# A change to a kernel

A Trainium2 kernel in Tile. Each change is traced through the code before it is run; then its result is given, and at the end why.

## The inputs

From the reference program:

~~~python
D_MODEL = 2048
BATCH = 1
SEQ = 256
DEPTH = 2
EXPAND = 2
D_INNER = EXPAND * D_MODEL
N_MIXERS = 2
N_GLA = (DEPTH + 1) // 2
N_RET = DEPTH // 2
EPS = 1e-6
GLA_HEADS = 4
GLA_DK = D_MODEL // 2
GLA_HEAD_K = GLA_DK // GLA_HEADS
GLA_HEAD_V = D_INNER // GLA_HEADS
GLA_GATE_RANK = 16
GLA_GATE_TEMP = 16.0
GLA_CHUNK = 64
RET_HEADS = 8
RET_DK = D_MODEL
RET_HEAD_K = RET_DK // RET_HEADS
RET_HEAD_V = D_INNER // RET_HEADS
RET_CHUNK = 64
ROPE_BASE = 10000.0
kernel_name = "hybrid_gla_retnet_trunk"
_drawn_inputs = setup_inputs
def setup_inputs(seed: int = 0) -> dict:
    key = jax.random.key(seed)
    ks = jax.random.split(key, 16)
    nrm = lambda k, shape, fan_in: jax.random.normal(k, shape, jnp.float32) * fan_in ** -0.5
    x = jax.random.normal(ks[0], (BATCH, SEQ, D_MODEL), jnp.float32)
    offsets = jax.random.randint(ks[1], (BATCH, 1), 0, 1024, dtype=jnp.int32)
    positions = offsets + jnp.arange(SEQ, dtype=jnp.int32)[None, :]
    gla_in = 2 * GLA_DK + 2 * D_INNER
    ret_in = 2 * RET_DK + 2 * D_INNER
    return {
        "x": x,
        "positions": positions,
        "gla_norm": 1.0 + 0.02 * jax.random.normal(ks[2], (N_GLA, D_MODEL), jnp.float32),
        "gla_w_in": nrm(ks[3], (N_GLA, D_MODEL, gla_in), D_MODEL),
        "gla_w_a1": nrm(ks[4], (N_GLA, D_MODEL, GLA_GATE_RANK), D_MODEL),
        "gla_w_a2": nrm(ks[5], (N_GLA, GLA_GATE_RANK, GLA_DK), GLA_GATE_RANK),
        "gla_b_a": 0.1 * jax.random.normal(ks[6], (N_GLA, GLA_DK), jnp.float32),
        "gla_head_g": 1.0 + 0.02 * jax.random.normal(ks[7], (N_GLA, D_INNER), jnp.float32),
        "gla_w_out": nrm(ks[8], (N_GLA, D_INNER, D_MODEL), D_INNER),
        "ret_norm": 1.0 + 0.02 * jax.random.normal(ks[9], (N_RET, D_MODEL), jnp.float32),
        "ret_w_in": nrm(ks[10], (N_RET, D_MODEL, ret_in), D_MODEL),
        "ret_gn_g": 1.0 + 0.02 * jax.random.normal(ks[11], (N_RET, D_INNER), jnp.float32),
        "ret_gn_b": 0.02 * jax.random.normal(ks[12], (N_RET, D_INNER), jnp.float32),
        "ret_w_out": nrm(ks[13], (N_RET, D_INNER, D_MODEL), D_INNER),
        "final_norm": 1.0 + 0.02 * jax.random.normal(ks[14], (D_MODEL,), jnp.float32),
    }
def setup_inputs(seed=0):
    import zlib
    import numpy as np
    out = dict(_drawn_inputs(seed))
    spreads = {}
    factors = {'gla_head_g': 4.294,
     'ret_norm': 2.983,
     'ret_gn_g': 6.26,
     'ret_gn_b': 6.318,
     'final_norm': 2.78}
    for name, (base, spread) in spreads.items():
        noise = np.random.default_rng([zlib.crc32(name.encode()), seed]).standard_normal(out[name].shape)
        drawn = base * np.exp(spread * noise) if base else spread * noise
        out[name] = __import__('jax').numpy.asarray(drawn.astype(out[name].dtype))
    for name, factor in factors.items():
        out[name] = (out[name] * factor).astype(out[name].dtype)
    return out
~~~

## The kernel

This version passes the check below. Parts that the changes do not touch are left out, as marked.

~~~python
from collections import deque
from contextlib import ExitStack
import numpy as np
import concourse.bass as bass
import concourse.tile as tile
from concourse import mybir
from concourse._compat import with_exitstack
F32 = mybir.dt.float32
F32R = mybir.dt.float32r
BF16 = mybir.dt.bfloat16
I32 = mybir.dt.int32
AF = mybir.ActivationFunctionType
ALU = mybir.AluOpType
P = 128
SEQ = 256
D = 2048
EPS = 1e-6
NKT = D // P
GW = 512
SUB = 2
NSUB = NKT // SUB
QK = 4
LOOK = 3
DMA_LOOK = 6
NRAW = 8
GLA_H, RET_H, HK = 4, 8, 256
LEVELS = [1, 2, 4, 8, 16, 32, 64]
SCALE = 1.0 / 16.0
TWO_PI = 2.0 * np.pi
def _two_pi_pieces(count):
    whole = 6283185307179586476925286766559005768394
    unit = 10**39
    out, taken = [], 0
    for i in range(count):
        shift = 5 + 8 * i
        upto = whole * 2**shift // unit
        out.append(float(upto - taken * 2**8 if i else upto) / 2.0**shift)
        taken = upto
    return out
MAGIC = 1.5 * 2.0**23
PI_F32 = float(np.nextafter(np.float32(np.pi), np.float32(0)))
S_GN, S_HG, S_RN, S_BA, S_IF = 0, 16, 48, 64, 72
S_N = 73
S_HEAD = 16
WARM = 10
SPARE = {"lc": ("ao", "rqk", "rv", "rg", "ro"), "qk": ("ao", "ro")}
def _spare(load):
    return [NRAW + n for n, kinds in enumerate(SPARE.values()) if load[0][0] in kinds]
def _plan():
    loads, subs = [], []
    def load(gid, j):
        loads.append((gid, j))
        return len(loads) - 1
    def use(c, pre=None, post=()):
        subs.append((c, pre, post))
    def plain(gid, js=range(NSUB)):
        for j in js:
            use(load(gid, j))
    def pair(g, v, q=None, order=None):
        order = (order or UNIT).split()
        x = [load(g, 0), load(g, 1)] if order[0] == "P1" else []
        z = []
        later = max(("P3", "P6"), key=order.index)
        for n, tok in enumerate(order):
            kind, i = tok[0], tok[1:]
            if kind in "qvg":
                plain({"q": q, "v": v, "g": g}[kind], [int(i)])
            elif tok == "z":
                z += [load(v, 2), load(v, 3)]
            elif tok == "P2":
                plain(g, [2, 3])
            else:
                if tok == "P1" and not x:
                    x += [load(g, 0), load(g, 1)]
                for j in range(2):
                    post = []
                    if tok == later:
                        post.append((z[j], (v, j)))
                    if tok == "P1":
                        post.append((x[j], (v, j)))
                    if tok == "P6":
                        post.append((x[j], (g, 2 + j)))
                    use(z[j] if tok in ("P3", "P7") else x[j], z[j] if tok == "P6" else None, post)
    def out_cols_of(name, half, cut, joint):
        for c in (0, 2):
            cols = [(name, half, c + n) for n in range(2)]
            if joint[c // 2]:
                pair(cols[1], cols[0])
                continue
            late = [range(NSUB)] if c or not cut else [range(cut), range(cut, NSUB)]
            for js in late:
                for x in cols:
                    plain(x, js)
    for half in range(2):
        for h in (2 * half, 2 * half + 1):
            plain(("aqk", h))
            for g in (2 * h, 2 * h + 1):
                if g in JOINT["a"]:
                    pair(("ag", g), ("av", g))
                else:
                    plain(("av", g))
# ... lines 102 to 119 left out
    for i, (c, pre, post) in enumerate(subs):
        last[c] = i
        if pre is not None:
            last[pre] = max(last.get(pre, i), i)
    free = [-1 - n for n in range(NRAW)] + [-1] * len(SPARE)
    buf = []
    for c in range(len(loads)):
        b = min([*range(NRAW), *_spare(loads[c])], key=lambda n: free[n])
        buf.append(b)
        free[b] = last[c]
    return loads, subs, places, last, buf
UNIT = "P1 v4 z P3 v5 P5 v6 P6 P2 v7 P7 g4 g5 P8 g6 g7"
MIXED = "q0 q1 P1 q2 q3 q4 z P5 q5 P6 q6 q7 P2 P3 v4 v5 v6 P7 v7 g4 g5 P8 g6 g7"
WHOLE = " ".join(f"q{j}" for j in range(NSUB)) + " " + UNIT
def ret_order(h):
    return MIXED if h % 4 else WHOLE
CUT = 6
HEAD = 4
EARLY = 2
JOINT = {
    "a": (5, 7),
    ("ao", 0): (True, True),
    ("ao", 1): (False, True),
    ("ro", 0): (False, True),
    ("ro", 1): (False, False),
}
# ... lines 146 to 164 left out
):
    nc = tc.nc
    pool = lambda name, bufs, **kw: ctx.enter_context(tc.tile_pool(name=name, bufs=bufs, **kw))
    one = pool("one", 1)
    rs_p = pool("rs", 1)
# ... lines 170 to 172 left out
    v_p = pool("v", 2)
# ... lines 174 to 185 left out
    keep = tc.keep_in_program_order
    def const(shape, name, dtype=F32):
        return one.tile(shape, dtype, tag=name, name=name)
# ... lines 189 to 194 left out
    cur = {}
    last0 = len(subs) - (NSUB - HEAD)
    def acc(n, name, shape=(P, GW), which=None):
        out = []
        for i in range(n):
            k = slots[0] if which is None else which[i]
            if which is None:
                slots.rotate(-1)
            out.append(acc_p.tile(list(shape), F32, tag=f"acc{k}", name=f"{name}{i}"))
        return out
    def block(key):
        return w_all[places[key]].rearrange("p (k n) -> p k n", n=GW)
    def emit_raw(parts=1):
        c = emitted["raw"]
        if bufs[c] < NRAW:
            t = raw_p.tile([P, SUB, GW], F32, tag=f"raw{bufs[c]}", name=f"raw{c}")
        else:
            t = t4_p.tile([P, SUB, GW], F32, tag=list(SPARE)[bufs[c] - NRAW], name=f"raw{c}", bufs=1)
        src = block(loads[c])
# ... lines 214 to 217 left out
        def load(k, n=1):
            sl = slice(k * step, (k + n) * step)
            nc.sync.dma_start(t[:, sl, :], src[:, sl, :])
# ... lines 221 to 223 left out
    def emit_raws(c):
        c = cur["load"] = max(c, cur.get("load", 0))
        while emitted["raw"] < len(loads):
            n = emitted["raw"]
            h = held.get(bufs[n])
            if n > c and (n > c + DMA_LOOK + len(_spare(loads[n])) or (h is not None and last_use[h] >= emitted["sub"])):
                break
            emit_raw()
    def split_tiles(i):
        if i < last0:
            hi = hi_p.tile([P, SUB, GW], F32R, tag="hi", name=f"hi{i}")
            lo = lo_p.tile([P, SUB, GW], F32R, tag="lo", name=f"lo{i}")
            return hi, lo
        j = i - last0
        hi = xhl[:, j * SUB : (j + 1) * SUB].rearrange("p k a t -> p k (a t)")
        return hi, t4_p.tile([P, SUB, GW], F32R, tag="t4", name=f"tail{j}")
# ... lines 240 to 243 left out
        src = raws[c]
# ... lines 245 to 268 left out
    side = deque()
    def advance(n=1):
        for _ in range(n):
            while side:
                try:
                    next(side[0])
                    break
                except StopIteration:
                    side.popleft()
    def drain_side():
        while side:
            advance()
    def next_weights():
        i = state["sub"]
        while emitted["sub"] <= min(i + LOOK, len(subs) - 1):
            emit_split(2 if emitted["sub"] == 1 else 1)
        state["sub"] += 1
        return splits.pop(i)
    def mm3(ps, lhs, kt, t, hi, lo, q, begin=0, end=NKT):
        xh = lhs[:, kt, 0, t * P : (t + 1) * P]
        xl = lhs[:, kt, 1, t * P : (t + 1) * P]
        pin = keep if begin else lambda x: x
        pin(mm(ps, xh, hi[:, q, :], start=kt == begin, stop=False))
        pin(mm(ps, xh, lo[:, q, :], start=False, stop=False))
        pin(mm(ps, xl, hi[:, q, :], start=False, stop=kt == end - 1))
    def group_x(lhs, name, hook=None, deadline=None):
        ps = acc(2, f"{name}_ps")
        steps_x(ps, lhs, range(NSUB), hook, deadline)
        return ps
    def steps_x(ps, lhs, js, hook=None, deadline=None, end=NSUB):
        for j in js:
            if j == deadline:
                drain_side()
            hi, lo = next_weights()
            for q in range(SUB):
                for t in range(2):
                    mm3(ps[t], lhs, j * SUB + q, t, hi, lo, q, end=end * SUB)
            if hook is not None:
                hook(j)
            advance()
    def step_w(rhs, ps, j, given=True, early=False):
        hi, lo = next_weights()
        last = j == NSUB - 1
        order = [(q, c) for q in range(SUB) for c in range(4)]
# ... lines 313 to 332 left out
    def group_w(rhs, name, extra=None, ps=None):
        given = ps is not None
        ps = ps or acc(4, f"{name}_ps", (P, 2, SEQ))
        for j in range(NSUB):
            step_w(rhs, ps, j, given, j < 3 and extra is not None and not given)
            if extra is not None:
                extra(j)
            advance()
        return ps
    def evac_w(ps, dst, name):
        tmp = t4_p.tile([P, 4, SEQ], F32, tag="t4", name=f"{name}_h2")
        with tc.high_priority():
            for c in range(4):
                nc.scalar.activation(tmp[:, c, :], ps[c][:, 1, :], AF.Copy)
                halves = lambda a: a.rearrange("p (z t) -> p z t", z=2)
                to = dst[:, c // 2, :].rearrange("p (z k t) -> p z k t", z=2, k=2)[:, :, c % 2, :]
                nc.vector.tensor_tensor(to, halves(ps[c][:, 0, :]), halves(tmp[:, c, :]), ALU.add)
    begun, closed = set(), set()
    def three(ps, xh, xl, hi, lo, q, stop):
        start, again = id(ps) not in begun, {"skip_group_check": id(ps) in closed}
        begun.add(id(ps))
        pin = keep if cur.get("pin") else lambda x: x
        pin(mm(ps, xh, hi[:, q, :], start=start, stop=False, **again))
        pin(mm(ps, xh, lo[:, q, :], start=False, stop=False, **again))
        pin(mm(ps, xl, hi[:, q, :], start=False, stop=stop, **again))
        if stop:
            closed.add(id(ps))
    def product(ps, left, stop=False):
        for j in range(2):
            hi, lo = next_weights()
            for q in range(SUB):
                k = j * SUB + q
                three(ps, left(k, 0), left(k, 1), hi, lo, q, stop and k == QK - 1)
    def direct(lhs, ps, j, stop=False):
        hi, lo = next_weights()
        for t in range(2):
            cols = slice(t * P, (t + 1) * P)
            for q in range(SUB):
                kt = j * SUB + q
                three(ps[t], lhs[:, kt, 0, cols], lhs[:, kt, 1, cols], hi, lo, q, stop and q == SUB - 1)
    def sums_in_rs(name):
        s = rs_p.tile([P, 4, QK, 2, P], F32R, tag="rs", name=name)
        cur["s_whole"] = s
        return lambda n: s[:, 2 * n : 2 * n + 2]
    def sums_in_v(name):
        return lambda n: v_p.tile([P, 2, QK, 2, P], F32R, tag="v", name=f"{name}{n}")
    def make_sums(lhs, name, where):
        s = cur["s"] = [None] * 4
        room = where(name)
        tt = nc.vector.tensor_tensor
        y = [t4_p.tile([P, QK, SEQ], F32, tag="t4", name=f"{name}_y{i}") for i in range(2)]
        for i in range(2):
            part = lhs[:, i * QK : (i + 1) * QK].bitcast(F32)
            tt(y[i], part[:, :, 0, :], part[:, :, 1, :], ALU.add)
        yield
        one_, two = slice(0, P), slice(P, SEQ)
        f = [t4_p.tile([P, 2, QK, P], F32, tag="t4", name=f"{name}_f{i}") for i in range(2)]
        f3, f5, f6, f7 = f[0][:, 0], f[0][:, 1], f[1][:, 0], f[1][:, 1]
        tt(f5, y[0][:, :, two], y[1][:, :, two], ALU.subtract)
        tt(f6, f5, y[0][:, :, one_], ALU.subtract)
        yield
        tt(f3, f6, y[1][:, :, one_], ALU.add)
        tt(f7, y[0][:, :, one_], y[0][:, :, two], ALU.subtract)
        yield
        for i, x in ((0, f3), (1, f5), (2, f6), (3, f7)):
            if i % 2 == 0:
                two_ = room(i // 2)
                s[i], s[i + 1] = two_[:, 0], two_[:, 1]
            keep(nc.scalar.activation(s[i][:, :, 0, :], x, AF.Copy))
            keep(tt(s[i][:, :, 1, :], x, s[i][:, :, 0, :].bitcast(F32), ALU.subtract))
            if i % 2:
                yield
    def keep_sums(name):
        kept = dram_p.tile([P, 4 * QK * 2 * P], F32R, tag=name, name=f"{name}_kept")
        keep(nc.gpsimd.dma_start(kept, cur["s_whole"].rearrange("p i k a t -> p (i k a t)")))
        cur["kept"] = kept
    def reload_sums(name):
        room = sums_in_rs(name)
        cur["s"] = [room(i // 2)[:, i % 2] for i in range(4)]
        s = cur["s_whole"]
        nc.gpsimd.dma_start(s.rearrange("p i k a t -> p (i k a t)"), cur["kept"])
    def get_resid(name):
        r = rs_p.tile([P, 2, D], F32, tag="rs", name=name)
        nc.gpsimd.dma_start(r, cur["resid_at"])
        cur["resid"] = r
    def put_resid(name):
        at = dram_p.tile([P, 2, D], F32, tag=name, name=name)
        nc.scalar.dma_start(at, cur["resid"])
        cur["resid_at"] = at
    def rsqrt(y, m, n, name):
        s = st_p.tile([P, 4, n], F32, tag="nw", name=f"{name}_nw")
        a, b = s[:, 0, :], s[:, 1, :]
        nc.vector.tensor_scalar(a.bitcast(I32), m.bitcast(I32), 1, None, ALU.logical_shift_right)
        nc.vector.tensor_scalar(b.bitcast(I32), a.bitcast(I32), -1, 0x5F3759DF, ALU.mult, ALU.add)
        for it in range(3):
            nc.vector.scalar_tensor_tensor(a, b, -0.5, m, ALU.mult, ALU.mult)
            nc.vector.tensor_tensor(a, a, b, ALU.mult)
            nc.vector.scalar_tensor_tensor(y if it == 2 else b, a, 1.5, b, ALU.add, ALU.mult)
    def split_scaled(dst, src, scale):
        nc.scalar.activation(dst[:, 0], src, AF.Copy, scale=scale)
        nc.vector.scalar_tensor_tensor(
            dst[:, 1], src, scale, dst[:, 0].bitcast(F32), ALU.mult, ALU.subtract
        )
    sm = const([P, 96], "smalls")[:, 0:S_N]
    ident = const([P, P], "ident")
    cur["resid"] = rs_p.tile([P, 2, D], F32, tag="rs", name="resid")
    xhl = const([P, NKT, 2, SEQ], "xhl", F32R)
    ogt = const([P, NKT, 2, SEQ], "ogt", F32R)
    trig = const([P, 2, SEQ], "trig")
    rr = const([P, 2, 2], "rr")
    r2_ = const([P, 2, 2], "r2")
    fin = const([P, 1, 2], "fin")
    ssum = const([P, 2, 4], "ssum")
    mask_t = gn_p.tile([P, 8, P], BF16, tag="gn", name="mask")
    pat = const([P, 512], "pat", BF16)
    warm = sg_p.tile([P, 2, GW], F32, tag="sg", name="warm")[:, 0, 0:P]
    nc.gpsimd.memset(warm, 0.0)
    warm_ps = mis_p.tile([P, GW], F32, tag="mis", name="warm_ps")
    for _ in range(WARM):
# ... lines 452 to 458 left out
    def load_xt(c):
        t = t4_p.tile([P, 4, SEQ], F32, tag="t4", name=f"xt{c}")
        xts[c] = t
        def load(lo, hi, eng=nc.sync):
            eng.dma_start(t[:, lo:hi, :], x_t[:, c * 4 + lo : c * 4 + hi, :])
        return load
    def first(*ins):
        for x in ins:
            tc.stamp_issue_order_token(x.ins, "first")
    def make_xhl(kt):
        src, g = xts[kt // 4][:, kt % 4, :], head[:, kt : kt + 1]
        if kt > 0:
            a = nc.scalar.activation(xhl[:, kt, 0], src, AF.Copy, scale=g)
        else:
            a = nc.vector.tensor_scalar(xhl[:, kt, 0], src, g, None, ALU.mult)
        b = nc.vector.scalar_tensor_tensor(
            xhl[:, kt, 1], src, g, xhl[:, kt, 0].bitcast(F32), ALU.mult, ALU.subtract
        )
        if kt < 8:
            first(a, b)
    head = v_p.tile([P, 4 * GW], F32, tag="v", name="head")[:, 0 : S_HEAD + 4 * SEQ]
    xts[0] = head[:, S_HEAD : S_HEAD + 4 * SEQ].rearrange("p (k t) -> p k t", t=SEQ)
    def load_head(eng, lo, hi):
        at = slice(lo and S_HEAD + lo * SEQ, S_HEAD + hi * SEQ)
        eng.dma_start(head[:, at], x_head[:, at])
# ... lines 484 to 493 left out
    wa1_src = t4_p.tile([P, NKT, 16], F32, tag="qk", name="wa1_src", bufs=1)
# ... lines 495 to 499 left out
    wa1 = t4_p.tile([P, NKT, 48], F32R, tag="lc", name="wa1", bufs=1)
# ... lines 501 to 503 left out
    ones_r = const([P, P], "ones_r", F32R)
    nc.gpsimd.memset(ones_r.bitcast(F32), 1.0)
    ones = const([P, 88], "ones")[:, 0:16]
    nc.gpsimd.memset(ones, 1.0)
    wa2 = []
    def token_norm(r, name, ts=slice(0, 2)):
        n = ts.stop - ts.start
        m = st_p.tile([P, n], F32, tag="m", name=f"{name}_m")
        ss = st_p.tile([P, n], F32, tag="ss", name=f"{name}_ss")
        nc.vector.tensor_reduce(ss, ssum[:, ts, :], mybir.AxisListType.X, ALU.add)
        nc.vector.tensor_scalar(m, ss, 1.0 / D, EPS, ALU.mult, ALU.add)
        rsqrt(r[:, 0, ts], m, n, name)
    def square_sum(t, c):
        junk = sg_p.tile([P, GW], F32, tag="sg", name="sqj")
        return nc.scalar.activation(
            junk, cur["resid"][:, t, c * GW : (c + 1) * GW], AF.Square, accum_out=ssum[:, t, c : c + 1]
        )
    zs = sc_p.tile([80, SEQ], F32R, tag="dm", name="zs", bufs=1)
    nc.gpsimd.memset(zs.bitcast(F32), 0.0)
    zps = mis_p.tile([48, 2, SEQ], F32, tag="mis", name="zps")
    def first_group(j):
        if j == 0:
            for kt in (2, 3):
                make_xhl(kt)
            first(
                nc.scalar.activation(wa1[:, :, 0:16], wa1_src, AF.Copy),
                nc.vector.tensor_tensor(
# ... lines 531 to 538 left out
        if j == 6:
            keep(nc.sync.dma_start(ident, ident_in))
            wr = t4_p.tile([80, 2, GW], F32, tag="t4", name="wa2_src")
# ... lines 542 to 546 left out
            for hh in range(2):
                t = gn_p.tile([80, GW], F32R, tag="gn", name=f"wa2_{hh}")
# ... lines 549 to 554 left out
        for kt in kts if j else ():
            mm(zps, wa1[:, kt, :], xhl[:, kt, :, :], start=kt == 0, stop=kt == NKT - 1)
        if 0 < j < NSUB - 1:
            for kt in (2 * j + 2, 2 * j + 3):
                make_xhl(kt)
    def gate_low_rank():
        for t in range(2):
            keep(nc.sync.dma_start(cur["resid"][:, t, :], x_n[:, t, :]))
            yield
        nc.gpsimd.dma_start(mask_t, mask_in)
        for c in range(8):
            square_sum(c // 4, c % 4)
            if c % 2:
                yield
        token_norm(rr, "n1")
        nc.vector.tensor_tensor(rr[:, 1, :], rr[:, 0, :], rr[:, 0, :], ALU.mult)
        za = t4_p.tile([16, 4, SEQ], F32, tag="t4", name="za")
        nc.scalar.activation(za[:, 0, :], zps[0:16, 1, :], AF.Copy)
        nc.scalar.activation(za[:, 1, :], zps[32:48, 0, :], AF.Copy)
        nc.vector.tensor_tensor(za[:, 2, :], zps[0:16, 0, :], za[:, 0, :], ALU.add)
        nc.vector.tensor_tensor(za[:, 2, :], za[:, 2, :], za[:, 1, :], ALU.add)
        dg = t4_p.tile([P, 2, P], F32, tag="t4", name="dg")
        for t in range(2):
            nc.vector.tensor_scalar(dg[:, t, :], ident, rr[:, 0, t : t + 1], None, ALU.mult)
        yield
        rb = mis_p.tile([16, SEQ], F32, tag="mis", name="rb")
        for t in range(2):
            mm(rb[:, t * P : (t + 1) * P], ones, dg[:, t, :], start=True, stop=True)
        zt = za[:, 3, :]
        nc.vector.tensor_tensor(zt, rb, za[:, 2, :], ALU.mult)
        nc.vector.tensor_copy(zs[0:16], zt)
        nc.vector.tensor_tensor(zs[32:48], zt, zs[0:16].bitcast(F32), ALU.subtract)
        nc.vector.tensor_copy(zs[64:80], zt)
        yield
    def v_evac(ps, r2, name):
        v = v_p.tile([P, 2, 2, GW], F32R, tag="v", name=name)
        for t in range(2):
            nc.scalar.activation(v[:, t, 0, :], ps[t], AF.Copy, scale=r2[:, t : t + 1])
            nc.vector.scalar_tensor_tensor(
                v[:, t, 1, :], ps[t], r2[:, t : t + 1], v[:, t, 0, :].bitcast(F32), ALU.mult, ALU.subtract
            )
        return v
    def g_evac(ps, r, name):
        sg = sg_p.tile([P, 2, GW], F32, tag="sg", name=name)
        for t in range(2):
            keep(nc.scalar.activation(sg[:, t, :], ps[t], AF.Silu, scale=r[:, t : t + 1]))
        return sg
    def o_mms(sc, v, ps):
        for t in range(2):
            steps = [(0, 0)] if t == 0 else [(0, 1), (1, 2)]
            for n, (s, blk) in enumerate(steps):
                ah = sc[:, 0, blk * P : (blk + 1) * P]
                al = sc[:, 1, blk * P : (blk + 1) * P]
                end = n == len(steps) - 1
                mm(ps[t], ah, v[:, s, 0, :], start=n == 0, stop=False)
                mm(ps[t], ah, v[:, s, 1, :], start=False, stop=False)
                mm(ps[t], al, v[:, s, 0, :], start=False, stop=end)
    def transpose_out(src, kt0, scale0, dst, name):
        for half in range(2):
            tp = mis_p.tile([P, 2, SEQ], F32, tag="mis", name=f"{name}_tp{half}")
# ... lines 615 to 631 left out
    def split_scores(sc32, sc):
        nc.scalar.activation(sc[:, 0, :], sc32, AF.Copy)
        nc.vector.tensor_tensor(sc[:, 1, :], sc32, sc[:, 0, :].bitcast(F32), ALU.subtract)
    def gla_decay(h, box):
        lc = t4_p.tile([P, 2, 512], F32, tag="lc", name=f"lc{h}", bufs=1)
        tot = st_p.tile([P, 4, 2], F32, tag="tot", name=f"tot{h}")
        yp = mis_p.tile([P, 2, SEQ], F32, tag="mis", name=f"y{h}")
# ... lines 639 to 642 left out
        t = t4_p.tile([P, 2, 512], F32, tag="t4", name=f"ya{h}")
# ... lines 644 to 659 left out
    def gla_scores(h, box):
# ... lines 661 to 663 left out
        ps = [lev_p.tile([P, 4, P], F32, tag="lev", name=f"lv{h}_{t}") for t in range(2)]
        diag = mis_p.tile([P, 2, P], F32, tag="mis", name=f"dg{h}")
        s32 = sc_p.tile([P, 3, P], F32, tag="s32", name=f"s32_{h}", bufs=1)
        tt = nc.vector.tensor_tensor
        def pair_mm(o, w):
            for kt in range(2):
                mm(o, w[:, 1, kt * P : (kt + 1) * P], w[:, 1, SEQ + kt * P : SEQ + (kt + 1) * P],
                   start=kt == 0, stop=kt == 1)
        qkp = t4_p.tile([P, 2, 512], F32R, tag="t4", name=f"qkp{h}")
        qk32 = t4_p.tile([P, 512], F32, tag="t4", name=f"qk32_{h}")
# ... lines 674 to 676 left out
        def diag_mm():
            for kt in range(2):
                for part in range(2):
                    src = qkp[:, part].rearrange("p (z k t) -> p z k t", z=2, k=2)[:, :, kt, :]
                    mm(diag, ones_r, src, start=kt + part == 0, stop=kt + part == 2)
        def at(a, start, *dims):
            return bass.AP(a.tensor, a.offset + start, [a.ap[0], *[list(d) for d in dims]])
        todo = [diag_mm]
        for li, B in enumerate(LEVELS):
            n = P // B
            w = t4_p.tile([P, 2, 512], F32, tag="t4", name=f"w{h}_{li}")
# ... lines 688 to 694 left out
            else:
                end = st_p.tile([P, 2, 1], F32, tag="ref", name=f"ref{h}")
# ... lines 697 to 709 left out
        w = t4_p.tile([P, 2, 512], F32, tag="t4", name=f"w{h}_x")
# ... lines 711 to 720 left out
        sc = sc_p.tile([P, 2, 384], F32R, tag="sc", name=f"sc{h}")
        m = t4_p.tile([P, 8, P], F32, tag="t4", name=f"m{h}")
# ... lines 723 to 727 left out
        for li, B in enumerate(LEVELS):
# ... lines 729 to 737 left out
    def gla_head(h):
# ... lines 739 to 742 left out
        if h > 0:
            banks = acc(2, f"gqk{h}_ps", (P, 2, SEQ))
            banks += [lev_p.tile([P, 2, SEQ], F32, tag="lev", name=f"gqk{h}_ps{c}") for c in (2, 3)]
        ps = group_w(xhl, f"gqk{h}", None if h else first_group, banks)
        drain_side()
        def scores():
            yield from gla_scores(h, hw)
        qk = t4_p.tile([P, 2, 2 * SEQ], F32, tag="qk", name=f"qk{h}", bufs=1)
# ... lines 751 to 762 left out
        sso = st_p.tile([P, 2, 2], F32, tag="sso", name=f"sso{h}")
        def o_part(gi):
            g = 2 * h + gi
            if gi == 0:
                drain_side()
            po = [mis_p.tile([P, GW], F32, tag="mis", name=f"go{g}_ps{t}") for t in range(2)]
            o_mms(hw["sc"], vs[gi], po)
            o = o_p.tile([P, 2, GW], F32, tag="o", name=f"go{g}")
            with tc.high_priority():
                for t in range(2):
                    nc.scalar.activation(o[:, t, :], po[t], AF.Copy, scale=r[:, t : t + 1])
                    nc.scalar.activation(po[t], o[:, t, :], AF.Square, accum_out=sso[:, t, gi : gi + 1])
            os_.append(o)
            if gi == 1:
                side.append(og_part(0))
        def og_part(gj):
            g = 2 * h + gj
            if gj == 0:
                yield
                m = st_p.tile([P, 2], F32, tag="m", name=f"hm{h}")
                hr = st_p.tile([P, 2], F32, tag="hr", name=f"hr{h}")
# ... lines 784 to 796 left out
            yield from transpose_out(
                lambda t, j: o[:, t, j * P : (j + 1) * P],
                (g % 4) * 4,
                S_HG + 4 * g,
                ogt,
                f"got{g}",
            )
        def joint_turn(tok):
            if tok == "v4":
                o_part(0)
            elif tok == "g5":
                o_part(1)
            else:
                advance()
        for gi in range(2):
            g = 2 * h + gi
            if g in JOINT["a"]:
                v = v_p.tile([P, 2, 2, GW], F32R, tag="v", name=f"gv{g}")
                sg = sg_p.tile([P, 2, GW], F32, tag="sg", name=f"gsg{g}")
                o = o_p.tile([P, 2, GW], F32, tag="o", name=f"ge{g}")
# ... lines 817 to 820 left out
                values_and_gates(
                    xhl, UNIT, acc(4, f"ge{g}_ps", which=banks), lambda: v, lambda: sg, lambda: o, r, r2, joint_turn
                )
                continue
            def v_hook(j):
                if h > 0 and gi == 1 and j == 1:
                    o_part(0)
                if h == 1 and gi == 1 and j > 1:
                    if j == 2:
                        cur["making"] = make_sums(ogt, "osum", sums_in_v)
                    if j < 6:
                        next(cur["making"])
            def g_hook(j):
                if h == 0 and gi == 1 and j == 5:
                    o_part(0)
                if gi == 1 and j == (6 if h == 0 else 2):
                    o_part(1)
                if gi == 1 and h == 1 and j == 3:
                    next(cur["making"])
            if h == 0 and gi == 1:
                drain_side()
                side.append(scores())
            if h == 2 and gi == 0:
                side.append(make_sums(xhl, "xsum", sums_in_rs))
            pv = group_x(xhl, f"gv{g}", v_hook)
            vs.append(v_evac(pv, r2, f"gv{g}"))
            sgs.append(g_evac(group_x(xhl, f"gg{g}", g_hook), r, f"gsg{g}"))
        if 2 * h + 1 not in JOINT["a"]:
            drain_side()
        side.append(og_part(1))
    def out_cols(c, ps, t, first, final):
        dst = cur["resid"][:, t, c * GW : (c + 1) * GW]
        nc.vector.tensor_tensor(dst, ps, dst, ALU.add)
        if not first:
            square_sum(t, c)
        if final:
            nc.vector.tensor_tensor(dst, dst, fns[c], ALU.mult)
    fns = {}
    def out_transposes(c):
        return transpose_out(
            lambda t, j: cur["resid"][:, t, c * GW + j * P : c * GW + (j + 1) * P],
            4 * c,
            S_RN + 4 * c,
            xhl,
            f"xt2_{c}",
        )
    def out_pair(c, first, name, final=False):
        lhs, s = ogt, cur["s"]
        B, A, C, V1 = acc(4, f"{name}e{c}_ps", which=list(slots))
        slots.rotate(-2)
        onward = not (first or final)
        P5 = lev_p.tile([P, GW], F32, tag="lev", name=f"{name}e{c}_p5")
        plain = lambda kt0, t: lambda k, a: lhs[:, kt0 + k, a, t * P : (t + 1) * P]
        summed = lambda i: lambda k, a: s[i][:, k, a, :]
        u3 = t4_p.tile([P, 2, GW], F32, tag="t4", name=f"{name}e{c}_u3")[:, 0, :]
        def join(col, t, src, op=ALU.add):
            dst = cur["resid"][:, t, col * GW : (col + 1) * GW]
            if op == ALU.add:
                keep(nc.vector.tensor_tensor(dst, src, dst, ALU.add))
            else:
                keep(nc.vector.tensor_tensor(dst, dst, src, ALU.subtract))
        held_back = []
        def whole(col, t, now=False):
            if final and col == c and not now:
                held_back.append((col, t))
                return
            if not first:
                a = square_sum(t, col)
            if final:
                keep(a)
                dst = cur["resid"][:, t, col * GW : (col + 1) * GW]
                keep(nc.vector.tensor_tensor(dst, dst, fns[col], ALU.mult))
        late = deque([out_transposes(c)] if onward else [])
        def turn():
            advance()
            if late:
                next(late[0], None)
        g = c + 1
        cur["pin"] = final
        product(A, plain(0, 0), stop=True)
        advance()
        direct(lhs, (C, V1), 4)
        join(g, 0, A)
        advance()
        product(C, summed(0))
        advance()
        direct(lhs, (C, V1), 5)
        drain_side()
        product(P5, summed(1), stop=True)
        direct(lhs, (C, V1), 6)
        for t in range(2):
            join(c, t, P5)
        product(A, summed(2), stop=True)
        product(B, plain(4, 0))
        join(c, 0, A, ALU.subtract)
        direct(lhs, (C, V1), 7, stop=True)
        product(A, summed(3), stop=True)
        with tc.high_priority():
            keep(nc.scalar.activation(u3, A, AF.Copy))
        join(c, 0, C)
        whole(c, 0)
        direct(lhs, (B, A), 4)
        join(c, 1, u3, ALU.subtract)
        join(c, 1, V1)
        whole(c, 1)
        direct(lhs, (B, A), 5)
        turn()
        product(A, plain(4, 1))
        turn()
        direct(lhs, (B, A), 6)
# ... lines 931 to 935 left out
        direct(lhs, (B, A), 7, stop=True)
# ... lines 937 to 946 left out
    def norm_row(c):
        fns[c] = gn_p.tile([P, GW], F32, tag="gn", name=f"fn{c}")
        nc.gpsimd.dma_start(fns[c], final_norm[c * GW : (c + 1) * GW].partition_broadcast(P))
    def out_last(name):
# ... lines 951 to 960 left out
        for t in range(2):
            dst = cur["resid"][:, t, 3 * GW : 4 * GW]
            nc.vector.tensor_tensor(dst, part[t], dst, ALU.add)
        for t in range(2):
            out_cols(0, ps[t], t, False, True)
        norm_row(3)
        slots.rotate(-1)
        out_pair(1, False, name, True)
    def out_half(first, final, name, cut=0, hook=None, joint=(False, False)):
        pend = {}
        for c in range(4):
            if joint[c // 2]:
                if c % 2 == 0:
                    out_pair(c, first, name)
                continue
            if cut and c == 0:
                if True:
                    for i in range(2):
                        pend[i] = acc(2, f"{name}{i}_ps")
                        steps_x(pend[i], ogt, range(cut), lambda j: hook(i, j))
                    get_resid(f"{name}_resid")
                    for i in range(2):
                        steps_x(pend[i], ogt, range(cut, NSUB), lambda j: hook(1, j))
            ps = pend[c] if c in pend else group_x(ogt, f"{name}{c}", deadline=None if c else 5)
            for t in range(2):
                out_cols(c, ps[t], t, first, final)
            if first or final:
                continue
            side.append(out_transposes(c))
            if joint[1] and c == 0:
                side.append(make_sums(ogt, "osum", sums_in_v))
    def rsqrt_col(y, sq, rest, name):
        s = st_p.tile([P, 4], F32, tag="nw", name=f"{name}_nw")
        a, b, h, hr = s[:, 0:1], s[:, 1:2], s[:, 2:3], s[:, 3:4]
        nc.vector.tensor_scalar(hr, rest, -0.5, None, ALU.mult)
        nc.scalar.activation(a, sq, AF.Ln, scale=1.0 / D, bias=rest)
        nc.vector.tensor_scalar(h, sq, -0.5 / D, hr, ALU.mult, ALU.add)
        nc.scalar.activation(b, a, AF.Exp, scale=-0.5)
        nc.vector.tensor_scalar(a, b, h, b, ALU.mult, ALU.mult)
        nc.vector.tensor_scalar(y, a, 1.5, b, ALU.add, ALU.mult)
    def out_tail():
# ... lines 1002 to 1005 left out
        for t in range(2):
            pre = st_p.tile([P, 4], F32, tag="pre", name=f"pre{t}")
# ... lines 1008 to 1024 left out
            sq = st_p.tile([P, 2], F32, tag="sq", name=f"sq{t}")
            last = o_p.tile([P, 2, GW], F32, tag="o", name=f"last{t}")[:, 0, :]
            for n in range(2):
                dst = cur["resid"][:, t, base + n * half : base + (n + 1) * half]
                nc.vector.tensor_tensor(dst, ps[n] if t else ps[0][:, n * half : (n + 1) * half], dst, ALU.add)
                junk = sg_p.tile([P, half], F32, tag="sg", name="sqj")
# ... lines 1031 to 1051 left out
    def rotary_tables():
        pi = t4_p.tile([P, 4, SEQ], F32, tag="t4", name="ang")
        ang, u1, u0 = pi[:, 1, :], pi[:, 2, :], pi[:, 3, :]
        ii = t4_p.tile([P, SEQ], I32, tag="t4", name="pos")
# ... lines 1056 to 1094 left out
    def ret_tasks(h, qk, r, r2, box):
        tt = lambda *x: keep(nc.vector.tensor_tensor(*x))
        a = t4_p.tile([P, 4, SEQ], F32, tag="t4", name=f"ra{h}")
        b = t4_p.tile([P, 4, SEQ], F32, tag="t4", name=f"rb{h}")
# ... lines 1099 to 1101 left out
        dm = sc_p.tile([P, 384], F32, tag="dm", name=f"dm{h}", bufs=1)
# ... lines 1103 to 1106 left out
        gg = gn_p.tile([P, GW], F32, tag="gn", name=f"gg{h}")
        gb = gn_p.tile([P, GW], F32, tag="gn", name=f"gb{h}")
# ... lines 1109 to 1114 left out
        qs = t4_p.tile([P, 2, 2, SEQ], F32R, tag="t4", name=f"rqs{h}")
        ks = t4_p.tile([P, 2, 2, P], F32R, tag="t4", name=f"rks{h}")
        for dst, src in ((qs, a[:, 0:2, :]), (ks, a[:, 2:4, 0:P])):
            nc.scalar.activation(dst[:, 0], src, AF.Copy)
            tt(dst[:, 1], src, dst[:, 0].bitcast(F32), ALU.subtract)
        ps = mis_p.tile([P, 384], F32, tag="mis", name=f"rs{h}")
# ... lines 1121 to 1127 left out
        s32 = sc_p.tile([P, 384], F32, tag="s32", name=f"rs32_{h}", bufs=1)
        sc = sc_p.tile([P, 2, 384], F32R, tag="sc", name=f"rsc{h}")
# ... lines 1130 to 1133 left out
        po = [mis_p.tile([P, GW], F32, tag="mis", name=f"ro{h}_ps{t}") for t in range(2)]
        o_mms(sc, box["v"], po)
        o = o_p.tile([P, 2, GW], F32, tag="o", name=f"ro{h}")
        mv = st_p.tile([P, 2, 2], F32, tag="mv", name=f"mv{h}")
# ... lines 1138 to 1149 left out
        m = st_p.tile([P, 2], F32, tag="m", name=f"rm{h}")
        hr = st_p.tile([P, 2], F32, tag="hr", name=f"ra_{h}")
# ... lines 1152 to 1169 left out
    def step(n=1):
        for _ in range(n):
            if tasks:
                try:
                    next(tasks[0])
                except StopIteration:
                    tasks.popleft()
    def ret_head(h):
        lhs = xhl
# ... lines 1179 to 1181 left out
        q_ps += [lev_p.tile([P, 2, SEQ], F32, tag="lev", name=f"rqk{h}_ps{c}") for c in (2, 3)]
# ... lines 1183 to 1186 left out
        def qk_done():
            if h == 0:
                token_norm(r2_, "n2")
                nc.vector.tensor_tensor(r2_[:, 1, :], r2_[:, 0, :], r2_[:, 0, :], ALU.mult)
            qk = t4_p.tile([P, 4, SEQ], F32, tag="qk", name=f"rqk{h}", bufs=1)
            tmp = t4_p.tile([P, 4, SEQ], F32, tag="t4", name=f"rqk{h}_h2")
            for c in range(4):
                nc.scalar.activation(tmp[:, c, :], q_ps[c][:, 1, :], AF.Copy)
                nc.vector.tensor_tensor(qk[:, c, :], q_ps[c][:, 0, :], tmp[:, c, :], ALU.add)
            box["qk"] = qk
        def q_step(j):
            step_w(lhs, q_ps, j)
            if j == NSUB - 1:
                qk_done()
        def tile_of(key, pool_, shape, dtype, name):
            def get():
                if key not in box:
                    box[key] = pool_.tile(shape, dtype, tag=key, name=name)
                return box[key]
            return get
# ... lines 1207 to 1209 left out
        order = ret_order(h)
# ... lines 1211 to 1229 left out
        def banks(n):
            if n not in box:
                box[n] = acc(1, f"re{h}_ps{n}", which=[at[n]])[0]
            return box[n]
        values_and_gates(lhs, order, banks, v, sg, o, r, r2, turn, q_step)
    def values_and_gates(lhs, order, banks, v, sg, o, r, r2, turn, q_step=None):
        if not callable(banks):
            banks = banks.__getitem__
        A, B, C, V1 = (lambda n=n: banks(n) for n in range(4))
        plain = lambda kt0, t: lambda k, a: lhs[:, kt0 + k, a, t * P : (t + 1) * P]
        summed = lambda i: lambda k, a: cur["s"][i][:, k, a, :]
# ... lines 1241 to 1243 left out
        def v_split(t):
            sc = r2[:, t : t + 1]
            keep(nc.scalar.activation(v()[:, t, 0, :], o()[:, t, :], AF.Copy, scale=sc))
            keep(nc.vector.scalar_tensor_tensor(
                v()[:, t, 1, :], o()[:, t, :], sc, v()[:, t, 0, :].bitcast(F32), ALU.mult, ALU.subtract
            ))
        def g_done(t):
            src = A()
            if t == 0:
                tt(sg()[:, 0, :], B(), sg()[:, 0, :], ALU.add)
                src = sg()[:, 0, :]
            nc.scalar.activation(sg()[:, t, :], src, AF.Silu, scale=r[:, t : t + 1])
# ... lines 1256 to 1264 left out
        for tok in order.split():
# ... lines 1266 to 1287 left out
            if tok in ("v7", "P7"):
# ... lines 1289 to 1291 left out
                if {"v7", "P7"} <= done:
                    tt(o()[:, 1, :], V1(), o()[:, 1, :], ALU.add)
                    v_split(1)
            if tok == "g7":
                for t in range(2):
                    g_done(t)
# ... lines 1298 to 1300 left out
    def out_steps(i, j):
        step()
    for h in range(2):
        gla_head(h)
    slots = deque((2, 3, 0, 1))
    out_half(True, False, "ga", joint=JOINT["ao", 0])
    slots = deque((2, 3, 0, 1))
    put_resid("resid_x")
    for h in range(2, 4):
        gla_head(h)
    get_resid("gb_resid")
    slots = deque((2, 3, 0, 1))
    out_half(False, False, "gb", joint=JOINT["ao", 1])
    put_resid("resid_g")
    if True:
        tasks.append(make_sums(xhl, "sums", sums_in_rs))
        for h in range(4):
            if h == 1:
                keep_sums("sums")
            ret_head(h)
    slots = deque((0, 1, 2, 3))
# ... lines 1322 to 1336 left out
    for li, B in enumerate(LEVELS):
# ... lines 1338 to 1348 left out
    return mask, np.eye(P, dtype=np.float32), dm, inv_freq[:, None]
def _cols(v):
    return np.ascontiguousarray(v.reshape(-1, P).T)
def _slots(a):
    return np.ascontiguousarray(np.concatenate([a[:P], a[P:][::-1]], axis=0))
# ... lines 1354 to 1357 left out
    def add(key, a):
        groups[key] = a.reshape(NSUB, SUB, P, GW).transpose(0, 2, 1, 3).reshape(NSUB, P, SUB * GW)
# ... lines 1360 to 1408 left out
def kernel(**inputs):
# ... lines 1410 to 1414 left out
    for name, a in laid.items():
        arrays[f"in_{name}"] = a
        args.append(nc.dram_tensor(f"in_{name}", a.shape, mybir.dt.from_np(a.dtype), kind="ExternalInput").ap())
    args.append(nc.dram_tensor("out_0", (SEQ, D), F32, kind="ExternalOutput").ap())
# ... lines 1419 to 1423 left out
~~~

## The check

Each version is built for the chip and then run in the instruction-level simulator with its race detector on. The run must end, and the outputs must be finite and agree with the reference within bounds. A version can fail by a data race, a semaphore race, a deadlock, NaN or inf, wrong values, a read of memory that it has not written, or a refusal by the build. The simulator fills memory that was never written with NaN and refuses most reads of bytes that still belong to an earlier tile. Tile gives a tile its slot at its first write; tiles of one tag take their slots in the order in which the code first writes them, while other ready work may be reordered; a deadlock over slots is found when the kernel is built.

## Change 1, to the kernel above

~~~diff
--- before.py
+++ after.py
@@ -85,7 +85,7 @@
         for c in (0, 2):
             cols = [(name, half, c + n) for n in range(2)]
             if joint[c // 2]:
-                pair(cols[1], cols[0])
+                pair(cols[1], cols[0], order=LATE if cols[0] == ("ao", 0, 0) else None)
                 continue
             late = [range(NSUB)] if c or not cut else [range(cut), range(cut, NSUB)]
             for js in late:
@@ -130,6 +130,7 @@
     return loads, subs, places, last, buf
 UNIT = "P1 v4 z P3 v5 P5 v6 P6 P2 v7 P7 g4 g5 P8 g6 g7"
 MIXED = "q0 q1 P1 q2 q3 q4 z P5 q5 P6 q6 q7 P2 P3 v4 v5 v6 P7 v7 g4 g5 P8 g6 g7"
+LATE = "P1 P2 z P3 v4 P5 v5 P6 v6 v7 P7 g4 g5 P8 g6 g7"
 WHOLE = " ".join(f"q{j}" for j in range(NSUB)) + " " + UNIT
 def ret_order(h):
     return MIXED if h % 4 else WHOLE
@@ -137,7 +138,7 @@
 HEAD = 4
 EARLY = 2
 JOINT = {
-    "a": (5, 7),
+    "a": (3, 5, 7),
     ("ao", 0): (True, True),
     ("ao", 1): (False, True),
     ("ro", 0): (False, True),
@@ -376,8 +377,8 @@
         return lambda n: s[:, 2 * n : 2 * n + 2]
     def sums_in_v(name):
         return lambda n: v_p.tile([P, 2, QK, 2, P], F32R, tag="v", name=f"{name}{n}")
-    def make_sums(lhs, name, where):
-        s = cur["s"] = [None] * 4
+    def make_sums(lhs, name, where, into="s"):
+        s = cur[into] = [None] * 4
         room = where(name)
         tt = nc.vector.tensor_tensor
         y = [t4_p.tile([P, QK, SEQ], F32, tag="t4", name=f"{name}_y{i}") for i in range(2)]
@@ -415,6 +416,10 @@
         r = rs_p.tile([P, 2, D], F32, tag="rs", name=name)
         nc.gpsimd.dma_start(r, cur["resid_at"])
         cur["resid"] = r
+    def get_x():
+        cur["resid"] = rs_p.tile([P, 2, D], F32, tag="rs", name="resid")
+        for t in range(2):
+            nc.gpsimd.dma_start(cur["resid"][:, t, :], x_n[:, t, :])
     def put_resid(name):
         at = dram_p.tile([P, 2, D], F32, tag=name, name=name)
         nc.scalar.dma_start(at, cur["resid"])
@@ -435,7 +440,6 @@
         )
     sm = const([P, 96], "smalls")[:, 0:S_N]
     ident = const([P, P], "ident")
-    cur["resid"] = rs_p.tile([P, 2, D], F32, tag="rs", name="resid")
     xhl = const([P, NKT, 2, SEQ], "xhl", F32R)
     ogt = const([P, NKT, 2, SEQ], "ogt", F32R)
     trig = const([P, 2, SEQ], "trig")
@@ -513,10 +517,11 @@
         nc.vector.tensor_reduce(ss, ssum[:, ts, :], mybir.AxisListType.X, ALU.add)
         nc.vector.tensor_scalar(m, ss, 1.0 / D, EPS, ALU.mult, ALU.add)
         rsqrt(r[:, 0, ts], m, n, name)
-    def square_sum(t, c):
+    def square_sum(t, c, src=None):
         junk = sg_p.tile([P, GW], F32, tag="sg", name="sqj")
+        src = cur["resid"][:, t] if src is None else src
         return nc.scalar.activation(
-            junk, cur["resid"][:, t, c * GW : (c + 1) * GW], AF.Square, accum_out=ssum[:, t, c : c + 1]
+            junk, src[:, c * GW : (c + 1) * GW], AF.Square, accum_out=ssum[:, t, c : c + 1]
         )
     zs = sc_p.tile([80, SEQ], F32R, tag="dm", name="zs", bufs=1)
     nc.gpsimd.memset(zs.bitcast(F32), 0.0)
@@ -558,12 +563,14 @@
             for kt in (2 * j + 2, 2 * j + 3):
                 make_xhl(kt)
     def gate_low_rank():
+        xs = []
         for t in range(2):
-            keep(nc.sync.dma_start(cur["resid"][:, t, :], x_n[:, t, :]))
+            xs.append(v_p.tile([P, D], F32, tag="v", name=f"x_n{t}"))
+            keep(nc.sync.dma_start(xs[t], x_n[:, t, :]))
             yield
         nc.gpsimd.dma_start(mask_t, mask_in)
         for c in range(8):
-            square_sum(c // 4, c % 4)
+            square_sum(c // 4, c % 4, xs[c // 4])
             if c % 2:
                 yield
         token_norm(rr, "n1")
@@ -804,8 +811,12 @@
         def joint_turn(tok):
             if tok == "v4":
                 o_part(0)
+                if h == 1:
+                    cur["making"] = make_sums(ogt, "osum", sums_in_v, "os")
             elif tok == "g5":
                 o_part(1)
+            elif h == 1 and tok in ("P3", "v5", "P5", "P6", "P8"):
+                next(cur["making"])
             else:
                 advance()
         for gi in range(2):
@@ -825,23 +836,16 @@
             def v_hook(j):
                 if h > 0 and gi == 1 and j == 1:
                     o_part(0)
-                if h == 1 and gi == 1 and j > 1:
-                    if j == 2:
-                        cur["making"] = make_sums(ogt, "osum", sums_in_v)
-                    if j < 6:
-                        next(cur["making"])
             def g_hook(j):
                 if h == 0 and gi == 1 and j == 5:
                     o_part(0)
                 if gi == 1 and j == (6 if h == 0 else 2):
                     o_part(1)
-                if gi == 1 and h == 1 and j == 3:
-                    next(cur["making"])
             if h == 0 and gi == 1:
                 drain_side()
                 side.append(scores())
-            if h == 2 and gi == 0:
-                side.append(make_sums(xhl, "xsum", sums_in_rs))
+            if h == 1 and gi == 0:
+                keep_sums("xsum")
             pv = group_x(xhl, f"gv{g}", v_hook)
             vs.append(v_evac(pv, r2, f"gv{g}"))
             sgs.append(g_evac(group_x(xhl, f"gg{g}", g_hook), r, f"gsg{g}"))
@@ -864,7 +868,7 @@
             xhl,
             f"xt2_{c}",
         )
-    def out_pair(c, first, name, final=False):
+    def out_pair(c, first, name, final=False, late_direct=False):
         lhs, s = ogt, cur["s"]
         B, A, C, V1 = acc(4, f"{name}e{c}_ps", which=list(slots))
         slots.rotate(-2)
@@ -899,21 +903,42 @@
         cur["pin"] = final
         product(A, plain(0, 0), stop=True)
         advance()
-        direct(lhs, (C, V1), 4)
-        join(g, 0, A)
-        advance()
-        product(C, summed(0))
-        advance()
-        direct(lhs, (C, V1), 5)
-        drain_side()
-        product(P5, summed(1), stop=True)
-        direct(lhs, (C, V1), 6)
-        for t in range(2):
-            join(c, t, P5)
-        product(A, summed(2), stop=True)
-        product(B, plain(4, 0))
-        join(c, 0, A, ALU.subtract)
-        direct(lhs, (C, V1), 7, stop=True)
+        if late_direct:
+            product(B, plain(4, 0))
+            join(g, 0, A)
+            advance()
+            product(C, summed(0))
+            while len(side) > 1:
+                advance()
+            advance()
+            direct(lhs, (C, V1), 4)
+            advance()
+            product(P5, summed(1), stop=True)
+            advance()
+            direct(lhs, (C, V1), 5)
+            for t in range(2):
+                join(c, t, P5)
+            drain_side()
+            product(A, summed(2), stop=True)
+            direct(lhs, (C, V1), 6)
+            join(c, 0, A, ALU.subtract)
+            direct(lhs, (C, V1), 7, stop=True)
+        else:
+            direct(lhs, (C, V1), 4)
+            join(g, 0, A)
+            advance()
+            product(C, summed(0))
+            advance()
+            direct(lhs, (C, V1), 5)
+            drain_side()
+            product(P5, summed(1), stop=True)
+            direct(lhs, (C, V1), 6)
+            for t in range(2):
+                join(c, t, P5)
+            product(A, summed(2), stop=True)
+            product(B, plain(4, 0))
+            join(c, 0, A, ALU.subtract)
+            direct(lhs, (C, V1), 7, stop=True)
         product(A, summed(3), stop=True)
         with tc.high_priority():
             keep(nc.scalar.activation(u3, A, AF.Copy))
@@ -971,7 +996,7 @@
         for c in range(4):
             if joint[c // 2]:
                 if c % 2 == 0:
-                    out_pair(c, first, name)
+                    out_pair(c, first, name, late_direct=first and c == 0 and name == "ga")
                 continue
             if cut and c == 0:
                 if True:
@@ -1302,10 +1327,15 @@
         step()
     for h in range(2):
         gla_head(h)
+        if h == 0:
+            side.append(make_sums(xhl, "xsum", sums_in_rs))
+    get_x()
+    cur["s"] = cur["os"]
     slots = deque((2, 3, 0, 1))
     out_half(True, False, "ga", joint=JOINT["ao", 0])
     slots = deque((2, 3, 0, 1))
     put_resid("resid_x")
+    reload_sums("xsum2")
     for h in range(2, 4):
         gla_head(h)
     get_resid("gb_resid")
~~~

### Trace

1. The diff, hunk by hunk.
 - `_plan`: group ("ao",0,0) takes `order=LATE`. `LATE` is a new module string.
 - `JOINT["a"]` gains 3, so h=1, gi=1 runs `values_and_gates`.
 - `make_sums(..., into="s")`; `get_x` is new (tag "rs", two gpsimd DMAs of `x_n`); the early `resid` tile goes.
 - `square_sum` takes `src`; `gate_low_rank` loads x into two tiles of tag "v".
 - `joint_turn` steps `cur["making"]` for h=1; the old hooks and the h==2 `make_sums` go; `keep_sums("xsum")` at h=1, gi=0.
 - `out_pair` gains `late_direct` (banks A, B, C, V1, P5), set for ga, c=0.
 - Driver: xsum queued after head 0; `get_x`, `cur["s"] = cur["os"]`, `reload_sums("xsum2")`.

2. Does the weight stream match its use? LATE lists P1 P2 z P3 v4 P5 v5 P6 v6 v7 P7 g4 g5 P8 g6 g7. The new branch runs A plain(0,0) = P1, B plain(4,0) = P2, C summed(0) = P3, direct 4, P5 summed(1), direct 5, A summed(2) = P6, direct 6, direct 7, then A summed(3) = P7. The tail is unchanged: direct 4, 5, P8, 6, 7. Both streams agree token by token. z is only a load and is consumed by P3. The second pair has `cols[0] == ("ao",0,2)`, so it keeps UNIT, and c=2 gives `late_direct` False.

3. Raw updates under LATE. x is used by P1, P5, P6, P8 and z by P3, P6, P7; these keep UNIT's relative order, and `later` is P6 in both. Moving P2 forward touches only separate loads (g,2) and (g,3). Four buffers are held by x and z; the others serve loads consumed at once, and `_plan` picks the buffer with the smallest `free`. How `places` is filled from loads and posts is left out.

4. Bank algebra. `three` sets start at a bank's first product. C now starts at summed(0) and V1 at direct 4; both stop at direct 7. B starts earlier and is next touched at the tail. `join(g, 0, A)` is emitted before summed(2) adds P6 into A, so column g still gets P1 alone and column c still subtracts P1+P6. P5 is joined after its stop. The PSUM page of the Trainium skill says a later start clears bits over the whole bank; each accumulator here is a full 2 KiB tile (512 fp32), so P2's start cannot clear another group's bits.

5. Is ogt complete when read? P1 reads kt 0..3, P2 reads 4..7 (groups 0 and 1, written for head 0; group 0 is drained at the end of head 0, group 1 in head 1). After head 1 the side deque may hold `og_part(0)` (kt 8..11) and `og_part(1)` (kt 12..15), because joint g=3 skips the drain. Direct j reads kt 2j and 2j+1. `while len(side) > 1: advance()` finishes `og_part(0)` before direct 4 and 5; `drain_side()` stands before direct 6. If only `og_part(1)` is left, the loop is empty and kt 8..11 is already written. Closed.

6. The xsum sums. The side deque after head 0 is `og_part(1)`, then `make_sums(xhl)`. Head 1's `group_w` is followed by `drain_side()`, so `s_whole` exists at `keep_sums("xsum")`. g=2 is not joint, so that line is reached. g=3 reads `cur["s"]` = xsum; osum goes to "os" and does not replace it. `sums_in_v` leaves `s_whole` alone as well.

7. Stepping osum. Nexts come at P3, v5, P5, P6, P8: five. The yields are: y sums, f5/f6, f3/f7, pair 0, pair 1: five. So pair 1 is written at the fifth next, at P8. Creation is at v4, before P3. That `values_and_gates` calls `turn` at each token is in left-out lines.

8. Could tag "v", with 2 buffers, deadlock? gv2 is last read by `o_part(0)` at v4. osum0 is first written at P6 and gv1's slot is long free. If gv3 is first written by `v_split` around v7, it takes gv2's slot. osum1 at P8 needs a third release: gv3's last read is `o_part(1)` at g5, which precedes P8. If gv3 were written before P6 instead, osum0 would take gv2's released slot. Either order closes.

9. x in tag "v" during head 0. `head` holds one slot, x_n0 takes the other, and x_n1 needs `head` released. `make_xhl` reads `head[:, kt]` up to kt 15, at j=6 of the first group. Would the sync DMA of x_n1 be emitted before that, and block? Where `gate_low_rank` is queued is left out. It reads `zps` at its seventh next, and `zps` stops only at j=7, so a start at the first `advance()` of that group would read an unfinished `zps`. Its eight yields fit the eight advances of gv0, before `v_evac` needs `rr`. On that placement the head reads come first. gv0 then waits only for x_n0's squares. Sizes: 2048 fp32 = 8 KiB, equal to the other v tiles.

10. Tag "rs", one buffer: xsum, resid, xsum2, gb_resid. xsum's last readers are g=3's products and the kept copy, both emitted before `get_x`. The resid writes by DMA precede the first `join`. `put_resid` reads resid before `reload_sums` writes. Each is 16 KiB, so space does not grow. `square_sum` in the gate now gets `xs[...]`, so printed code reads no `cur["resid"]` before `get_x`; ga has first=True, so it makes no out_transposes. The DMA page says same-queue DMAs are not ordered; kept and reloaded sums share a tracked DRAM tile, so completion waits order them.

11. Are heads 2 and 3 given the right sums? xhl is not written between head 1 and gb, so the stored copy equals what the removed h==2 block made. gb later builds osum into "s".

12. PSUM slots for g=3: head 1 starts at (0,1,2,3) and rotates by 2+2+2. Head 3 starts at (2,3,0,1), since head 2 rotates eight from (2,3,0,1). So joint g=3 meets (2,3,0,1) where g=7 meets (0,1,2,3); each takes all four banks. The spare raws in "lc" and "qk" reach at most 8 loads ahead: the first ao load can come once g=3's seventh load is reached, after `o_part(0)` drained the scores.

13. Weighing. No fault follows from printed lines. The riskiest new access is direct 4 and 5 reading kt 8..11 while head 1's output is pending; `while len(side) > 1: advance()` closes it. Next is osum1's slot, closed by g5 preceding P8. What remains rests on the unseen turn calls, `places` and gate placement. The forecast is a pass.

Verdict before the run: it passes the check (chance of passing: 86 in 100).

### Result

The version passed the check. It also gave the right result on a Trainium2 chip.

## Why change 1 passed

A near version read memory that it had not written, or went out of bounds:

~~~text
RuntimeError: Attempt to read data for sbuf tensor ogt_105 (id: 9) accessed memory that's uninitialized
~~~

From that version to this one:

~~~diff
--- before.py
+++ after.py
@@ -86,5 +86,5 @@
             cols = [(name, half, c + n) for n in range(2)]
             if joint[c // 2]:
-                pair(cols[1], cols[0])
+                pair(cols[1], cols[0], order=LATE if cols[0] == ("ao", 0, 0) else None)
                 continue
             late = [range(NSUB)] if c or not cut else [range(cut), range(cut, NSUB)]
@@ -131,4 +131,5 @@
 UNIT = "P1 v4 z P3 v5 P5 v6 P6 P2 v7 P7 g4 g5 P8 g6 g7"
 MIXED = "q0 q1 P1 q2 q3 q4 z P5 q5 P6 q6 q7 P2 P3 v4 v5 v6 P7 v7 g4 g5 P8 g6 g7"
+LATE = "P1 P2 z P3 v4 P5 v5 P6 v6 v7 P7 g4 g5 P8 g6 g7"
 WHOLE = " ".join(f"q{j}" for j in range(NSUB)) + " " + UNIT
 def ret_order(h):
@@ -868,5 +869,5 @@
             f"xt2_{c}",
         )
-    def out_pair(c, first, name, final=False):
+    def out_pair(c, first, name, final=False, late_direct=False):
         lhs, s = ogt, cur["s"]
         B, A, C, V1 = acc(4, f"{name}e{c}_ps", which=list(slots))
@@ -903,19 +904,40 @@
         product(A, plain(0, 0), stop=True)
         advance()
-        direct(lhs, (C, V1), 4)
-        join(g, 0, A)
-        advance()
-        product(C, summed(0))
-        advance()
-        direct(lhs, (C, V1), 5)
-        drain_side()
-        product(P5, summed(1), stop=True)
-        direct(lhs, (C, V1), 6)
-        for t in range(2):
-            join(c, t, P5)
-        product(A, summed(2), stop=True)
-        product(B, plain(4, 0))
-        join(c, 0, A, ALU.subtract)
-        direct(lhs, (C, V1), 7, stop=True)
+        if late_direct:
+            product(B, plain(4, 0))
+            join(g, 0, A)
+            advance()
+            product(C, summed(0))
+            while len(side) > 1:
+                advance()
+            advance()
+            direct(lhs, (C, V1), 4)
+            advance()
+            product(P5, summed(1), stop=True)
+            advance()
+            direct(lhs, (C, V1), 5)
+            for t in range(2):
+                join(c, t, P5)
+            drain_side()
+            product(A, summed(2), stop=True)
+            direct(lhs, (C, V1), 6)
+            join(c, 0, A, ALU.subtract)
+            direct(lhs, (C, V1), 7, stop=True)
+        else:
+            direct(lhs, (C, V1), 4)
+            join(g, 0, A)
+            advance()
+            product(C, summed(0))
+            advance()
+            direct(lhs, (C, V1), 5)
+            drain_side()
+            product(P5, summed(1), stop=True)
+            direct(lhs, (C, V1), 6)
+            for t in range(2):
+                join(c, t, P5)
+            product(A, summed(2), stop=True)
+            product(B, plain(4, 0))
+            join(c, 0, A, ALU.subtract)
+            direct(lhs, (C, V1), 7, stop=True)
         product(A, summed(3), stop=True)
         with tc.high_priority():
@@ -975,5 +997,5 @@
             if joint[c // 2]:
                 if c % 2 == 0:
-                    out_pair(c, first, name)
+                    out_pair(c, first, name, late_direct=first and c == 0 and name == "ga")
                 continue
             if cut and c == 0:
~~~

The weakest place is `direct(lhs, (C, V1), 4)` in ga's first pair. It reads `ogt` at kt 8 and 9, since `kt = j * SUB + q`; `direct` 5 reads kt 10 and 11. The code writes kt 8 to 11 in head 1's `og_part(0)` (g=2, `(g % 4) * 4` = 8). With 3 in `JOINT["a"]`, the `drain_side()` after the group loop no longer runs for head 1, so both `og_part` generators may still be queued. In the earlier kernel that drain emitted all of `og_part(0)` before ga.

The near version keeps the old order: one `product`, one `advance()`, then `direct` 4. Its message names `ogt` as uninitialized. The reads of kt 8 and 9 are the likely ones; its `drain_side()` comes only after `direct` 5.

This version first uses kt 0 to 7 (`product(A, plain(0, 0))`, `product(B, plain(4, 0))`), then `while len(side) > 1: advance()` finishes `og_part(0)`, and `drain_side()` stands before `direct` 6. `LATE` and the call's `order=` keep the weight stream in step. The deciding rule comes from the code and the message: Tile orders a read after writes already emitted, and cannot wait for a write emitted later.

The trace in hindsight. The forecast was right. Step 5 decided it: kt 8 to 11 pending, closed by the `while` loop, kt 12 to 15 by `drain_side()`. Recounts agree: five nexts against five yields of `make_sums`, eight yields in `gate_low_rank`, fourteen loads in a joint group with the seventh being v6. Steps 3, 7 and 9 rested on left-out lines (`places`, the `turn` calls, where the gate is queued), and step 12 on a starting order of `slots` that is not printed. The pass settles that these gave no failure here, and the chip run gave the right result too.

To carry over. When a change removes a drain before a consumer or lets generators stay queued across a phase, list for each early read the slices it touches and check that the generator writing them has passed the step that writes them, in emission order, before that read.
